# A change to a kernel

A Trainium2 kernel in raw Bass. Each change is traced through the code before it is run; then its result is given, and at the end why.

## The inputs

From the reference program:

~~~python
D_MODEL = 1024
BATCH = 1
SEQ = 1024
DEPTH = 1
DEC_BATCH = 1
DEC_SEQ = 32
PAST_LEN = 2048
CHUNK = 64
Q_BLOCK = 128
EPS = 1e-6
SB_HEADS = 8
SB_DIM = 64
SB_W = SB_HEADS * SB_DIM
MLA_HEADS = 8
MLA_NOPE = 64
MLA_ROPE = 32
MLA_V = 64
Q_RANK = 384
KV_RANK = 256
ROPE_THETA = 10000.0
MLA_W = MLA_HEADS * MLA_V
MIX_W = SB_W + MLA_W
SPLITS = (SB_W, 2 * SB_W, 3 * SB_W, 3 * SB_W + Q_RANK, 3 * SB_W + Q_RANK + KV_RANK)
IN_COLS = 3 * SB_W + Q_RANK + KV_RANK + MLA_ROPE
N_GROUPS = 4
EXP_PER_GROUP = 8
N_EXPERTS = N_GROUPS * EXP_PER_GROUP
TOP_K = 2
D_EXPERT = 256
kernel_name = 'streaming_hybrid_sb_mla_hmoe'
_drawn_inputs = setup_inputs
def setup_inputs(seed: int = 0) -> dict:
    key = jax.random.key(seed)
    ks = iter(jax.random.split(key, 48))
    f32 = jnp.float32
    def nrm(shape, scale=1.0):
        return jax.random.normal(next(ks), shape, f32) * scale
    def gain(n):
        return 1.0 + nrm((DEPTH, n), 0.05)
    D = D_MODEL
    return {
        'x_prompt': nrm((BATCH, SEQ, D)),
        'x_sample': nrm((DEC_BATCH, DEC_SEQ, D)),
        'cache_sb_k': nrm((DEPTH, DEC_BATCH, PAST_LEN, SB_HEADS, SB_DIM)),
        'cache_sb_v': nrm((DEPTH, DEC_BATCH, PAST_LEN, SB_HEADS, SB_DIM)),
        'cache_mla_ckv': nrm((DEPTH, DEC_BATCH, PAST_LEN, KV_RANK)),
        'cache_mla_kpe': nrm((DEPTH, DEC_BATCH, PAST_LEN, MLA_ROPE)),
        'c_prompt': nrm((BATCH, D)),
        'c_sample': nrm((DEC_BATCH, D)),
        'w_ada': nrm((DEPTH, D, 6 * D), 0.5 * D ** -0.5),
        'b_ada': nrm((DEPTH, 6 * D), 0.02),
        'g_mix': gain(D),
        'w_in': nrm((DEPTH, D, IN_COLS), D ** -0.5),
        'g_sb_q': gain(SB_DIM),
        'g_sb_k': gain(SB_DIM),
        'g_qa': gain(Q_RANK),
        'w_qb': nrm((DEPTH, Q_RANK, MLA_HEADS * (MLA_NOPE + MLA_ROPE)), Q_RANK ** -0.5),
        'g_kva': gain(KV_RANK),
        'w_kvb': nrm((DEPTH, KV_RANK, MLA_HEADS * (MLA_NOPE + MLA_V)), KV_RANK ** -0.5),
        'g_mq_nope': gain(MLA_NOPE),
        'g_mk_nope': gain(MLA_NOPE),
        'g_mq_pe': gain(MLA_ROPE),
        'g_mk_pe': gain(MLA_ROPE),
        'w_out': nrm((DEPTH, MIX_W, D), MIX_W ** -0.5),
        'g_ffn': gain(D),
        'w_rg': nrm((DEPTH, D, N_GROUPS), D ** -0.5),
        'b_rg': nrm((DEPTH, N_GROUPS), 0.01),
        'w_re': nrm((DEPTH, D, N_EXPERTS), D ** -0.5),
        'b_re': nrm((DEPTH, N_EXPERTS), 0.01),
        'w_gate': nrm((DEPTH, N_EXPERTS, D, D_EXPERT), D ** -0.5),
        'w_up': nrm((DEPTH, N_EXPERTS, D, D_EXPERT), D ** -0.5),
        'w_down': nrm((DEPTH, N_EXPERTS, D_EXPERT, D), D_EXPERT ** -0.5),
    }
def setup_inputs(seed=0):
    import zlib
    import numpy as np
    out = dict(_drawn_inputs(seed))
    spreads = {}
    factors = {'cache_sb_k': 5.928,
     'cache_mla_ckv': 5.691,
     'cache_mla_kpe': 8.0,
     'g_sb_q': 8.0,
     'g_qa': 8.0,
     'w_qb': 2.675,
     'g_mq_nope': 8.0,
     'g_mk_nope': 8.0,
     'g_mq_pe': 8.0,
     'g_ffn': 3.109,
     'b_rg': 8.0,
     'b_re': 8.0}
    for name, (base, spread) in spreads.items():
        noise = np.random.default_rng([zlib.crc32(name.encode()), seed]).standard_normal(out[name].shape)
        drawn = base * np.exp(spread * noise) if base else spread * noise
        out[name] = __import__('jax').numpy.asarray(drawn.astype(out[name].dtype))
    for name, factor in factors.items():
        out[name] = (out[name] * factor).astype(out[name].dtype)
    return out
~~~

## The kernel

This version passes the check below. Parts that the changes do not touch are left out, as marked.

~~~python
from contextlib import ExitStack
import numpy as np
import concourse.bass as bass
from concourse import mybir
F32 = mybir.dt.float32
BF16 = mybir.dt.bfloat16
U32 = mybir.dt.uint32
I32 = mybir.dt.int32
ALU = mybir.AluOpType
ACT = mybir.ActivationFunctionType
AX = mybir.AxisListType
P = 128
D = 1024
KD = D // P
SEQ, DEC, PAST = 1024, 32, 2048
PT = SEQ // P
NT = PT + 1
# ... lines 18 to 28 left out
NG, EPG, NE, DE = 4, 8, 32, 256
# ... lines 30 to 49 left out
        self.engine, self.sem, self.base, self.n, self.total = engine, sem, 0, 0, 0
# ... lines 51 to 76 left out
def load_queries(nc, g, sp, t):
    b, rows = t % 2, slice(t * P, (t + 1) * P)
    sp.dma_start(g.q_s[:, b], g.qs_dram[:, :, rows].rearrange("a p t -> p a t")).then_inc(g.q_in[b], 16)
    sp.dma_start(g.q_m[:, b], g.qm_dram[:, :, rows].rearrange("h p t -> p h t")).then_inc(g.q_in[b], 16)
def tile_of_queries(nc, g, t):
    return nc.gpsimd.tensor_copy(g.q_tile[:, t % 2, :, 0:P // 2],
                                 g.ident[MK:MKT, MK + t:MK + t + 1].unsqueeze(2).broadcast_to([PT_ROWS, MH, P // 2]))
def load_keys(nc, g, sp, t):
    b, rows = t % 2, slice(t * P, (t + 1) * P)
    sp.dma_start(g.keys[:, :, rows], g.ks_dram[:, :, rows].rearrange("a p t -> p a t")).then_inc(g.q_in[b], 16)
# ... lines 87 to 90 left out
def phase_a(nc, io, g):
    with ExitStack() as stack:
# ... lines 93 to 119 left out
        def _(sp):
# ... lines 121 to 134 left out
        def _(pool):
            step = Steps(pool, pool_step)
            step(nc.gpsimd.memset(g.ident[:], 0.0))
            step(nc.gpsimd.affine_select(out=g.ident[:], in_=g.ident[:], compare_op=ALU.not_equal, fill=1.0,
# ... lines 139 to 144 left out
            own = g.ident[MK:MKT, MK:MKT].unsqueeze(2).broadcast_to([PT_ROWS, PT_ROWS, P // 2])
# ... lines 146 to 148 left out
            step(nc.gpsimd.memset(g.tri[:], 1.0))
            step(nc.gpsimd.memset(g.ones[:], 1.0))
            step(nc.gpsimd.affine_select(out=g.tri[:], in_=g.tri[:], compare_op=ALU.is_gt, fill=0.0,
                                         base=0, pattern=[[1, P]], channel_multiplier=-1))
        @block.scalar
        def _(act):
# ... lines 155 to 166 left out
        def _(pe):
            pe.wait_ge(const_ready, 1)
            pe.wait_ge(vec_in, 16 * len(VEC))
            nc.tensor.transpose(ps_vec[:, 0:80], vrows[:], g.ident[0:80, 0:80]).then_inc(vec_t, 1)
# ... lines 171 to 186 left out
            for k in range(KD):
                end = nc.tensor.transpose(g.U[k // 4][:, (k % 4) * P:(k % 4) * P + P], g.x[:, k * P:(k + 1) * P],
                                          g.ident[:])
# ... lines 190 to 193 left out
            for t in range(CT):
                end = nc.tensor.transpose(ps_mod[:, t * P:(t + 1) * P], mod_row[:, t * P:(t + 1) * P], g.ident[:])
            end.then_inc(mod_mm, 1)
        @block.vector
        def _(dve):
# ... lines 199 to 210 left out
            nc.vector.tensor_copy(g.rows[:], ps_row[:, 0:ROWW]).then_inc(row_done, 1)
            dve.wait_ge(row_done, 1)
            for name in ("g_mq_nope", "g_mq_pe"):
                part = g.rows[:, slice(*ROWS[name])]
# ... lines 215 to 220 left out
            for j in range(BLOCKS):
                at = j * CT
                nc.vector.tensor_tensor(g.modT[:, at:at + CT, :],
                                        ps_mod[:].rearrange("p (t c) -> p t c", t=CT)[:, :, 32 * j:32 * j + 2],
                                        g.vecT[:, at:at + CT].unsqueeze(2).broadcast_to([P, CT, 2]),
# ... lines 226 to 228 left out
            step(nc.vector.scalar_tensor_tensor(g.scale_a[:], g.modT[:, 8:16, :], 1.0,
                                                g.vecT[:, a:b].unsqueeze(2).broadcast_to([P, KD, 2]),
                                                ALU.add, ALU.mult))
def phase_b(nc, io, g):
    with ExitStack() as stack:
# ... lines 234 to 253 left out
        TA, TB, X = (m.ps(n, [P, 512]) for n in ("b_TA", "b_TB", "b_X"))
# ... lines 255 to 263 left out
        row = {n: g.rows[:, a:b] for n, (a, b) in ROWS.items()}
# ... lines 265 to 268 left out
        def tiles(engine, body, steps=None):
# ... lines 270 to 285 left out
        def _(sp):
# ... lines 287 to 337 left out
            for t in range(2):
                rows = slice(t * P, (t + 1) * P)
                sp.dma_start(g.cc[:, t], io["cache_mla_ckv"][rows, :]).then_inc(g.cc_in[t], 16)
                sp.dma_start(g.kc[:, t], io["cache_sb_k"][rows, :]).then_inc(g.kc_in[t], 16)
# ... lines 342 to 346 left out
        def _(pe):
            in_lat, in_q, in_k, in_v = g.w_in_loaded
            def transposes(dst, src, w, n, T, sem, wait):
                for s, v in wait:
                    pe.wait_ge(s, v)
                for j in range(n):
                    end = nc.tensor.transpose(dst[0:w, j * P:j * P + T], src(j), g.ident[0:T, 0:T])
                end.then_inc(sem, 1)
            def hT_of(i):
                T = width(i)
                pe.wait_ge(xn_done, i + 1)
                for k in range(KD):
                    end = nc.tensor.transpose(U[k // 4][:, (k % 4) * P:(k % 4) * P + T],
                                               x[0:T, k * P:(k + 1) * P], g.ident[0:T, 0:T])
# ... lines 361 to 371 left out
            def back(i, part):
                T = width(i)
                if part == 0:
# ... lines 375 to 378 left out
                    transposes(X, lambda j: qf[0:T, j, :], MK, 4, T, r2, [(kv_evac, i + 1)])
                elif part == 1:
                    transposes(TA, lambda j: qf[0:T, 4 + j, :], MK, 4, T, r3, [(e0, i + 1)])
                    transposes(TB, lambda j: kf[0:T, j, :], MK, 4, T, r4, [(e1, i + 1)])
                    transposes(X, lambda j: kf[0:T, 4 + j, :], MK, 4, T, r5, [(e2, i + 1)])
            def body(i):
# ... lines 385 to 406 left out
                for j in range(QR // P):
                    nc.tensor.transpose(TA[:, j * P:j * P + T], qlat[0:T, j * P:(j + 1) * P], g.ident[0:T, 0:T])
                for j in range(KR // P):
                    end = nc.tensor.transpose(TB[:, j * P:j * P + T], ckv[0:T, j * P:(j + 1) * P],
                                               g.ident[0:T, 0:T])
# ... lines 412 to 434 left out
                for c, dst in enumerate((X, TB)):
# ... lines 436 to 440 left out
            def sample():
                turn = lambda dst, src: nc.tensor.transpose(dst, src, g.ident[0:src.shape[0], 0:src.shape[0]])
# ... lines 443 to 498 left out
        def _(act):
# ... lines 500 to 506 left out
            def back(i, parts=(0, 1)):
                T = width(i)
                cols = bass.ds(i * P, T)
                if 0 in parts:
# ... lines 511 to 518 left out
                    nc.scalar.activation(qmT[:, 0:4, 0:T], X[0:MK, :].rearrange("p (j t) -> p j t", t=P)[:, :, 0:T],
                                         ACT.Copy).then_inc(e2, 1)
                if 1 in parts:
# ... lines 522 to 526 left out
                    nc.scalar.activation(g.kT_m[:, 4:8, cols],
                                         X[0:MK, :].rearrange("p (j t) -> p j t", t=P)[:, :, 0:T],
                                         ACT.Copy).then_inc(e5, 1)
            def body(i):
# ... lines 531 to 566 left out
                for c, src in enumerate((X, TB)):
# ... lines 568 to 615 left out
        def _(dve):
# ... lines 617 to 625 left out
            def hT_of(i):
                T, b = width(i), 1 if last(i) else 0
                dve.wait_ge(ht_mm, i + 1)
                for k in range(KD):
                    dst, src = hT[:, k, 0:T], U[k // 4][:, (k % 4) * P:(k % 4) * P + T]
                    if last(i):
                        dst = hT[:, k, :].rearrange("p (r t) -> p r t", t=DEC)
                        src = src.unsqueeze(1).broadcast_to([P, P // DEC, DEC])
# ... lines 634 to 655 left out
            def spread(ap, heads, width, T):
                return ap.unsqueeze(2).broadcast_to([T, heads, width])
            def body(i):
# ... lines 659 to 685 left out
                nc.vector.tensor_reduce(sth[0:T, 0:16], sq[0:T, :].rearrange("p (h d) -> p h d", d=SBD), AX.X,
# ... lines 687 to 690 left out
                for a, name in ((0, "g_sb_q"), (SBH, "g_sb_k")):
                    end = nc.vector.tensor_tensor(
                        qk[0:T, a:a + SBH, :], qk[0:T, a:a + SBH, :],
                        row[name][0:T].unsqueeze(1).broadcast_to([T, SBH, SBD]), ALU.mult)
# ... lines 695 to 701 left out
                nc.vector.tensor_reduce(sth[0:T, 0:8], sqh[:, :, 0:NOPE], AX.X, ALU.add)
                step(nc.vector.tensor_reduce(sth[0:T, 16:24], sqh[:, :, NOPE:], AX.X, ALU.add))
# ... lines 704 to 706 left out
                step(nc.vector.tensor_reduce(sth[0:T, 8:16], kn, AX.X, ALU.add))
# ... lines 708 to 718 left out
                gain = lambda name, w: row[name][0:T].unsqueeze(1).broadcast_to([T, MH, w])
                nc.vector.tensor_tensor(qf[0:T, :, 0:NOPE], qf[0:T, :, 0:NOPE], gain("g_mq_nope", NOPE), ALU.mult)
                nc.vector.tensor_tensor(kf[0:T, :, 0:NOPE], kf[0:T, :, 0:NOPE], gain("g_mk_nope", NOPE), ALU.mult)
                nc.vector.tensor_copy(kf[0:T, :, NOPE:],
                                      kpe[0:T, ROPE:2 * ROPE].unsqueeze(1).broadcast_to([T, MH, ROPE]))
                step(nc.vector.tensor_tensor(qf[0:T, :, NOPE:], qf[0:T, :, NOPE:], gain("g_mq_pe", ROPE), ALU.mult))
                half = ROPE // 2
                for a, b in ((0, half), (half, 0)):
                    end = nc.vector.tensor_tensor(
                        rot[0:T, :, a:a + half], qf[0:T, :, NOPE + b:NOPE + b + half],
                        rope_s(i, T)[:, a:a + half].unsqueeze(1).broadcast_to([T, MH, half]), ALU.mult)
                step(end)
                step(nc.vector.tensor_tensor(qf[0:T, :, NOPE:], qf[0:T, :, NOPE:],
                                             rope_c(i, T).unsqueeze(1).broadcast_to([T, MH, ROPE]), ALU.mult))
                nc.vector.tensor_tensor(qf[0:T, :, NOPE:], qf[0:T, :, NOPE:], rot[0:T], ALU.add
                                        ).then_inc(mla_norm, 1)
            def sample():
# ... lines 736 to 759 left out
                nc.vector.tensor_reduce(sth[:, 0:4], sq[:, 0:2 * PAIR].rearrange("p (h d) -> p h d", d=SBD), AX.X,
# ... lines 761 to 765 left out
                for a, name in ((0, "g_sb_q"), (2, "g_sb_k")):
                    end = nc.vector.tensor_tensor(heads[:, a:a + 2], heads[:, a:a + 2],
                                                  row[name].unsqueeze(1).broadcast_to([P, 2, SBD]), ALU.mult)
# ... lines 769 to 776 left out
                nc.vector.tensor_reduce(sth[:, 0:2], qq[:, :, 0:NOPE], AX.X, ALU.add)
                nc.vector.tensor_reduce(sth[:, 4:6], qq[:, :, NOPE:], AX.X, ALU.add)
                step(nc.vector.tensor_reduce(sth[:, 2:4], kk, AX.X, ALU.add))
# ... lines 780 to 784 left out
                gain = lambda name, w: row[name].unsqueeze(1).broadcast_to([P, 2, w])
# ... lines 786 to 793 left out
                for a, b in ((0, half), (half, 0)):
                    nc.vector.tensor_tensor(rot[:, 0:2, a:a + half], qp[:, :, b:b + half],
                                            rope_s(PT, P)[:, a:a + half].unsqueeze(1).broadcast_to([P, 2, half]), ALU.mult)
                step(nc.vector.tensor_copy(k2[:, :, NOPE:], kpe[:, ROPE:2 * ROPE].unsqueeze(1).broadcast_to([P, 2, ROPE])))
                step(nc.vector.tensor_tensor(qp, qp, rope_c(PT, P).unsqueeze(1).broadcast_to([P, 2, ROPE]), ALU.mult))
# ... lines 799 to 808 left out
def phase_cd(nc, io, g):
    with ExitStack() as stack:
# ... lines 811 to 839 left out
        S, M = (m.ps(n, [P, 512]) for n in ("c_S", "c_M"))
        wa_in = g.wa_in
        sum_mm, sum_out, mod_mm, mod_done = m.sems("c_sum_mm c_sum_out c_mod_mm c_mod_done")
        A, B, C, DB, E, F = (m.ps(n, [P, 512]) for n in ("c_A", "c_B", "c_C", "c_D", "c_E", "c_F"))
# ... lines 844 to 852 left out
        gain = g.rows[:, slice(*ROWS["g_mk_nope"])]
        w_nope = g.w_kvb[:].rearrange("p k (h n) -> p k h n", n=NOPE + MV)
        def tiles(engine, parts, steps=None):
            for n in range(PTILES + max(lag for lag, _ in parts)):
# ... lines 857 to 868 left out
        def turned_at(n, t0, cnt):
            if n % 2 == 0:
                return wT[:, t0:t0 + cnt, :]
            return spare[:, t0:t0 + cnt, :] if t0 < PTILES else wT_new.unsqueeze(1)
        @block.sync
        def _(sp):
# ... lines 875 to 877 left out
            def body(t, b, n):
                rows = bass.ds(t * P, P)
                if later(t, 1):
                    sp.wait_ge(t1b, t - 1)
                    sp.dma_start(cc[:, b], io["cache_mla_ckv"][rows, :]).then_inc(cc_in[b], 16)
                    sp.wait_ge(kn_done, t - 1)
                    parts_in(t)
                sp.dma_start(v_s[:, bass.ds(t, 1), :], io["cache_sb_v"][rows, :].unsqueeze(1)).then_inc(v_in, 16)
# ... lines 886 to 888 left out
                if later(t, 1):
                    sp.wait_ge(t1a, t - 1)
                    sp.dma_start(kc[:, b], io["cache_sb_k"][rows, :]).then_inc(kc_in[b], 16)
# ... lines 892 to 910 left out
        def _(pool):
# ... lines 912 to 939 left out
        def _(pe):
            def keys_turned(t, b, n):
# ... lines 942 to 945 left out
                for c, dst in enumerate((DB, E)):
                    for j in range(4):
                        end = nc.tensor.transpose(dst[0:MK, j * P:(j + 1) * P], kf[:, b, 4 * c + j, :], g.ident[:])
# ... lines 949 to 969 left out
            def cached_turned(t, b, n):
# ... lines 971 to 973 left out
                for j in range(4):
                    end = nc.tensor.transpose(A[:, j * P:(j + 1) * P], kc[:, b, j * P:(j + 1) * P], g.ident[:])
                end.then_inc(t1a, 1)
            def latents_turned(t, b, n):
# ... lines 978 to 980 left out
                for j in range(KR // P):
                    end = nc.tensor.transpose(B[:, j * P:(j + 1) * P], cc[:, b, j * P:(j + 1) * P], g.ident[:])
                end.then_inc(t1b, 1)
            def latent_keys(t, b, n):
# ... lines 985 to 987 left out
                for k in range(KR // P):
                    end = nc.tensor.matmul(C[:, :], lhsT=ccT[:, k, :], rhs=w_nope[:, k, :, 0:NOPE],
# ... lines 990 to 1001 left out
            def turned(t, b, n):
# ... lines 1003 to 1008 left out
                for c in range(CT):
                    end = nc.tensor.transpose(M[:, c * P:(c + 1) * P], mod_row[:, c * P:(c + 1) * P], g.ident[:])
# ... lines 1011 to 1016 left out
            def weights_turned(n, a):
# ... lines 1018 to 1021 left out
                for i, (t0, cnt) in enumerate(BATCHES):
# ... lines 1023 to 1027 left out
                    for j in range(cnt):
                        k = keys_of(t0 + j)
                        end = nc.tensor.transpose(dst[0:k, j * P:(j + 1) * P],
                                                  z[:, a, (t0 + j) * P:(t0 + j) * P + k], g.ident[:])
                    end.then_inc(tr, 1)
            def products(n, a):
                O = (C, DB)[n % 2]
# ... lines 1035 to 1052 left out
            def latent_values(a):
# ... lines 1054 to 1056 left out
                for j in range(KR // P):
                    end = nc.tensor.transpose(E[:, j * P:(j + 1) * P], pcn[:, j * P:(j + 1) * P], g.ident[:])
# ... lines 1059 to 1081 left out
        def _(act):
# ... lines 1083 to 1099 left out
            def norm(t, b, n):
# ... lines 1101 to 1103 left out
                nc.scalar.activation(kf[:, b, :, 0:NOPE], C[:, :].rearrange("p (h n) -> p h n", n=NOPE), ACT.Copy
# ... lines 1105 to 1152 left out
        def _(dve):
# ... lines 1154 to 1165 left out
            def norm(t, b, n):
# ... lines 1167 to 1169 left out
                nc.vector.tensor_reduce(ms[:, 0:MH], sq[:], AX.X, ALU.add).then_inc(ms_done, 1)
                dve.wait_ge(pc_in[b], 16 * n + 16)
                nc.vector.tensor_copy(kf[:, b, :, NOPE:], pc[:, b, :].unsqueeze(1).broadcast_to([P, MH, ROPE]))
                dve.wait_ge(rms_done, t + 1)
                step(nc.vector.reciprocal(ms[:, MH:], ms[:, MH:]))
                step(nc.vector.tensor_tensor(f, f, ms[:, MH:].unsqueeze(2).broadcast_to([P, MH, NOPE]), ALU.mult))
                nc.vector.tensor_tensor(f, f, gain.unsqueeze(1).broadcast_to([P, MH, NOPE]), ALU.mult
                                        ).then_inc(kn_done, 1)
            def modulation(t, b, n):
# ... lines 1179 to 1182 left out
                for j in range(BLOCKS):
                    at = 2 * KD * (half + 1) + j * CT
                    nc.vector.tensor_tensor(g.modT[:, at:at + CT, :],
                                            M[:].rearrange("p (t c) -> p t c", t=CT)[:, :, 32 * j:32 * j + 2],
                                            g.vecT[:, at:at + CT].unsqueeze(2).broadcast_to([P, CT, 2]),
                                            ALU.add).then_inc(mod_done, 1)
            def top(t, b=0, n=0, keys=P):
                dve.wait_ge(z_done, t + 1)
                nc.vector.tensor_reduce(tops[:, :, bass.ds(t, 1)], z[:, 2:4, bass.ds(t * P, keys)], AX.X, ALU.max
# ... lines 1192 to 1194 left out
            def largest():
                top(PTILES, keys=DEC)
                dve.wait_ge(top_done, PTILES + 1)
                nc.vector.tensor_reduce(sm[:, 2:4], tops[:], AX.X, ALU.max, negate=True).then_inc(mx_done, 1)
# ... lines 1199 to 1214 left out
            def latents_shared(a):
# ... lines 1216 to 1221 left out
                nc.vector.tensor_scalar(pcn[:], (C, DB)[n][:, 0:256], sm[:, 2 + a:3 + a], None, ALU.mult
# ... lines 1223 to 1227 left out
            def sticks_out(a):
                dve.wait_ge(pv, a + 3)
                for j in range(ROWG):
                    h = a * ROWG + j
                    end = nc.vector.tensor_copy(o_s[:, h * SBD:(h + 1) * SBD], (C, DB)[a][j * DEC:(j + 1) * DEC, 0:SBD])
# ... lines 1233 to 1251 left out
            step(nc.vector.tensor_tensor(g.scale_m[:], g.scale_m[:],
                                         g.vecT[:, a:b].unsqueeze(2).broadcast_to([P, KD, 2]), ALU.mult))
def phase_e(nc, io, g):
    with ExitStack() as stack:
# ... lines 1256 to 1267 left out
        T = [m.ps(n, [P, 512]) for n in ("e_TA", "e_TB", "e_TC")]
# ... lines 1269 to 1295 left out
        def _(sp):
# ... lines 1297 to 1308 left out
        def _(pool):
# ... lines 1310 to 1346 left out
        def _(pe):
# ... lines 1348 to 1384 left out
            def sticks_turned(n):
                for i, blocks in enumerate(fills(n)):
# ... lines 1387 to 1389 left out
                    for s, (hh, j) in enumerate(blocks):
                        end = nc.tensor.transpose(T[k % BANKS][:, s * P:(s + 1) * P], stick[:, n % 2, hh, j * P:(j + 1) * P],
                                                  g.ident[:])
                    end.then_inc(ts_mm, 1)
            def latents_turned(n):
                for i, blocks in enumerate(fills(n)):
# ... lines 1396 to 1399 left out
                    for s, (hh, j) in enumerate(blocks):
                        end = nc.tensor.transpose(T[k % BANKS][:, s * P:(s + 1) * P], w[:, hh, at + j * P:at + (j + 1) * P],
                                                  g.ident[:])
# ... lines 1403 to 1434 left out
        def _(act):
# ... lines 1436 to 1482 left out
        def _(dve):
# ... lines 1484 to 1497 left out
            def largest(n, hh):
# ... lines 1499 to 1501 left out
                nc.vector.tensor_reduce(sm[:, n % 2, hh:hh + 1], Z[:, hh, at:at + (t + 1) * P], AX.X, ALU.max, negate=True
# ... lines 1503 to 1522 left out
def phase_fr(nc, io, g):
    with ExitStack() as stack:
# ... lines 1525 to 1530 left out
        rows = m.sb("f_rows", [P, 3, 2, D])
# ... lines 1532 to 1545 left out
        idx = m.sb("f_idx", [P, NE])
        first_row = m.sb("f_first_row", [P, NE])
        lg = m.sb("f_lg", [P, GW + NE])
        gtop = m.sb("f_gtop", [P, 8])
        gat = m.sb("f_gat", [P, 8], U32)
        etop = m.sb("f_etop", [P, 8])
        eat = m.sb("f_eat", [P, 8], U32)
        top = m.sb("f_top", [P, 2, 2])
        eq = m.sb("f_eq", [P, NE])
        og = m.sb("f_og", [P, NG])
        ex = m.sb("f_ex", [P, 2, NG])
        masked = m.sb("f_masked", [P, NE])
        pick = m.sb("f_pick", [P, 2, 2, NE])
        both = m.sb("f_both", [P, 2, NE])
        cum = m.sb("f_cum", [P, NT + 1, NE])
        at = m.sb("f_at", [P, 2])
        dest = m.sb("f_dest", [P, 2, 2], U32)
        soft = m.sb("f_soft", [P, 2, 3])
        pair = m.sb("f_pair", [P, NT, 2, 2], U32)
        count = m.sb("f_count", [P, NE])
        cmax = m.sb("f_cmax", [1, 1])
        key = m.sb("f_key", [P, NE])
        own = m.sb("f_own", [NE, 1])
        rank = m.sb("f_rank", [NE, 1])
        free = m.sb("f_free", [NE, 1])
        base = m.sb("f_base", [NE, 1])
        spot = m.sb("f_spot", [NE, NE])
        keyi = m.sb("f_keyi", [1, NE], I32)
        orderf = m.sb("f_orderf", [1, NE])
        second_half = m.sb("f_second_half", [1, NE])
        gsum = m.sb("f_gsum", [P, NG])
        gkey = m.sb("f_gkey", [P, NG, NG])
        grank = m.sb("f_grank", [P, NG])
        ei = m.sb("f_ei", [NE, 1], I32)
        C = [m.ps(f"f_C{b}", [P, D]) for b in range(2)]
        B = m.ps("f_B", [P, D])
        R = m.ps("f_R", [P, 512])
        K = m.ps("f_K", [P, 512])
        w_in = g.wo_in
        x_in = m.sems("f_x_in0 f_x_in1")
        st_x2 = m.sems("f_st_x0 f_st_x1")
        listed = m.sems("f_listed0 f_listed1")
        (r_in, z_out, row_mm, row_act, row_dve, oT_mm, oT_done, pr_mm, x2_done, ssq, rms, h2_done,
         h2T_mm, h2T_done, rt_mm, lg_done, diff, soft_done, both_done, rank_mm, dest_done, st_h2, dve_step,
         pool_step, pad_done, sorted_done, pr_half, x2_half, sq_half, h2_half, h2T_half_mm, h2T_half) = m.sems(
            "f_r_in f_z_out f_row_mm f_row_act f_row_dve f_oT_mm f_oT_done f_pr_mm f_x2_done f_ssq "
            "f_rms f_h2_done f_h2T_mm f_h2T_done f_rt_mm f_lg_done f_diff f_soft_done f_both_done f_rank_mm "
            "f_dest_done f_st_h2 f_dve_step f_pool_step f_pad_done f_sorted_done "
            "f_pr_half f_x2_half f_sq_half f_h2_half f_h2T_half_mm f_h2T_half")
        END = NT - 1
        HALVES = (slice(0, D // 2), slice(D // 2, D))
        SIDE = 1 << 16
        block = stack.enter_context(nc.Block())
        def tile(n):
            i = ORDER[n]
            return i, DEC if i == PT else P, int(i == PT)
        SPREADS = [(rows[:, 0, 0, :], g.modT[:, 16:24, 0]), (rows[:, 1, 0, :], g.scale_m[:, :, 0]),
                   (rows[:, 2, 0, :], g.modT[:, 24:32, 0]), (rows[:, 0, 1, :], g.modT[:, 16:24, 1]),
                   (rows[:, 1, 1, :], g.scale_m[:, :, 1]), (rows[:, 2, 1, :], g.modT[:, 24:32, 1]),
                   (g.gate_m[:, 0, :], g.modT[:, 40:48, 0]), (g.gate_m[:, 1, :], g.modT[:, 40:48, 1])]
        BANKS = [B, C[1], B, C[1], B, C[1], C[1], B]
        @block.sync
        def _(sp):
            def rows_in(n):
                i, T, side = tile(n)
                if n >= 2:
                    sp.wait_ge(x2_done, n - 1)
                src = io["x_sample"] if side else io["x_prompt"][i * P:(i + 1) * P, :]
                sp.dma_start(xr[0:T, n % 2], src).then_inc(x_in[n % 2], 16)
            rows_in(0)
            rows_in(1)
            sp.dma_start(wr[:, :, 0:NG], io["w_rg"].rearrange("(k p) n -> p k n", p=P)).then_inc(r_in, 16)
            sp.dma_start(wr[:, :, GW:], io["w_re"].rearrange("(k p) n -> p k n", p=P)).then_inc(r_in, 16)
            sp.wait_ge(pad_done, 1)
            sp.dma_start(g.list_dram.rearrange("(p n) o -> p n o", p=P), pad[:]).then_inc(z_out, 16)
            for n in range(NT):
                i, T, side = tile(n)
                sp.wait_ge(x2_done, n + 1)
# ... lines 1624 to 1644 left out
        def _(pool):
# ... lines 1646 to 1653 left out
            for n in range(NT):
                i, T, side = tile(n)
                pool.wait_ge(dest_done, n + 1)
# ... lines 1657 to 1662 left out
        def _(pe):
            def spread(s):
                _, col = SPREADS[s]
# ... lines 1666 to 1668 left out
                for k in range(KD):
                    end = nc.tensor.transpose(BANKS[s][:, k * P:(k + 1) * P],
                                              col[:, k:k + 1].broadcast_to([P, P]), g.ident[:])
                end.then_inc(row_mm, 1)
            def sample_turned():
                for k in range(KD):
                    end = nc.tensor.transpose(K[:, k * DEC:(k + 1) * DEC], o[0:DEC, k * P:(k + 1) * P],
                                              g.ident[0:DEC, 0:DEC])
                end.then_inc(oT_mm, 1)
            def project(n, c, ks):
                i, T, side = tile(n)
                for k in ks:
                    end = nc.tensor.matmul(C[n % 2][:, c * 512:(c + 1) * 512], lhsT=g.oT[:, i, k, :],
                                           rhs=wo[:, k, c * 512:(c + 1) * 512], start=k == 0, stop=k == KD - 1)
                return end
            def sample_projected(n):
                pe.wait_ge(oT_done, 1)
                for k in range(KD):
                    for j in range(4):
                        r = j * DEC
                        end = nc.tensor.matmul(C[n % 2][r:r + DEC, 0:256], lhsT=oT[:, k, :],
                                               rhs=wo[:, k, j * 256:(j + 1) * 256], start=k == 0, stop=k == KD - 1,
                                               tile_position=(0, r))
                return end
            def turned(n):
                i, T, side = tile(n)
                if n == END:
                    pe.wait_ge(h2_half, 1)
                else:
                    pe.wait_ge(h2_done, n + 1)
                if n:
                    pe.wait_ge(h2T_done, n)
                else:
                    pe.wait_ge(row_dve, 4)
                    pe.wait_ge(row_act, 4)
                for k in range(KD):
                    if n == END and k == KD // 2:
                        end.then_inc(h2T_half_mm, 1)
                        pe.wait_ge(h2_done, n + 1)
                    end = nc.tensor.transpose(B[:, k * P:k * P + T], h2[0:T, k * P:(k + 1) * P], g.ident[0:T, 0:T])
                end.then_inc(h2T_mm, 1)
            def routed(n):
                i, T, side = tile(n)
                if n == END:
                    pe.wait_ge(h2T_half, 1)
                else:
                    pe.wait_ge(h2T_done, n + 1)
                if n:
                    pe.wait_ge(lg_done, n)
                else:
                    pe.wait_ge(r_in, 32)
                for k in range(KD):
                    if n == END and k == KD // 2:
                        pe.wait_ge(h2T_done, n + 1)
                    end = nc.tensor.matmul(R[0:T, 0:GW + NE], lhsT=h2T[:, k, 0:T], rhs=wr[:, k, :],
                                           start=k == 0, stop=k == KD - 1)
                end.then_inc(rt_mm, 1)
            def ranked(n):
# ... lines 1727 to 1738 stand in the diff
            for n in range(NT + 2):
                if n < NT:
                    i, T, side = tile(n)
                    if n >= 2:
                        pe.wait_ge(x2_done, n - 1)
                    if side:
                        pe.wait_ge(row_dve, 4)
                        sample_projected(n).then_inc(pr_mm, 1)
                    else:
                        if n == 0:
                            pe.wait_ge(w_in[0], 16)
                        end = project(n, 0, range(KD))
                        if n == END:
                            end.then_inc(pr_half, 1)
                        if n == 0:
                            spread(2)
                            spread(3)
                            pe.wait_ge(w_in[1], 16)
                        project(n, 1, range(4))
# ... lines 1758 to 1763 stand in the diff
                    project(n, 1, range(4, KD)).then_inc(pr_mm, 1)
                    if n == 0:
                        spread(6)
                        spread(7)
                if 1 <= n <= NT:
                    routed(n - 1)
                if n >= 2:
# ... lines 1771 to 1778 stand in the diff
                act.wait_ge(row_mm, s + 1)
                nc.scalar.activation(SPREADS[s][0], BANKS[s][:], ACT.Copy).then_inc(row_act, 1)
            def sample_out():
                act.wait_ge(oT_mm, 1)
                nc.scalar.activation(oT[:], K[:, 0:KD * DEC].rearrange("p (k t) -> p k t", t=DEC), ACT.Copy
                                     ).then_inc(oT_done, 1)
            def h2_out(n):
                i, T, side = tile(n)
                if n == END:
                    act.wait_ge(h2T_half_mm, 1)
                else:
                    act.wait_ge(h2T_mm, n + 1)
                if n:
                    act.wait_ge(rt_mm, n)
                if n == END:
                    for done, k in ((h2T_half, 0), (h2T_done, KD // 2)):
                        if k:
                            act.wait_ge(h2T_mm, n + 1)
                        nc.scalar.activation(h2T[:, k:k + KD // 2, :],
                                             B[:, k * P:(k + KD // 2) * P].rearrange("p (k t) -> p k t", t=P), ACT.Copy
                                             ).then_inc(done, 1)
                    return
                nc.scalar.activation(h2T[:, :, 0:T], B[:].rearrange("p (k t) -> p k t", t=P)[:, :, 0:T], ACT.Copy
                                     ).then_inc(h2T_done, 1)
            def norm_halves(n):
                b = n % 2
                act.wait_ge(x2_half, 1)
                act.wait_ge(h2_done, n - 1)
                nc.scalar.activation(junk[:, HALVES[0]], x2[:, b, HALVES[0]], ACT.Square, scale=D ** -0.5,
                                     accum_out=half_st[:, 0:1]).then_inc(sq_half, 1)
                act.wait_ge(sq_half, 1)
                nc.scalar.activation(half_st[:, 1:2], half_st[:, 0:1], ACT.Identity, bias=g.eps[:]).then_inc(sq_half, 1)
                act.wait_ge(x2_done, n + 1)
                nc.scalar.activation(junk[:, HALVES[1]], x2[:, b, HALVES[1]], ACT.Square, scale=D ** -0.5,
                                     accum_out=st[:, b, 0:1]).then_inc(ssq, 1)
# ... lines 1814 to 1816 left out
            def norm(n):
                i, T, side = tile(n)
                act.wait_ge(x2_done, n + 1)
# ... lines 1820 to 1826 left out
            def exponents(n):
# ... lines 1828 to 1834 left out
                if n < END - 1:
# ... lines 1836 to 1841 left out
            for n in range(NT + 1):
                if n:
                    h2_out(n - 1)
                if n < END:
                    norm(n)
                elif n == END:
                    norm_halves(n)
                else:
                    exponents(END - 1)
                if n and n != END:
                    exponents(n - 1)
        @block.vector
        def _(dve):
# ... lines 1855 to 1859 left out
            def constants():
# ... lines 1861 to 1869 left out
                step(V.tensor_copy(bias[:, 0:NG], g.rows[:, slice(*ROWS["b_rg"])]))
                step(V.tensor_copy(bias[:, GW:], g.rows[:, slice(*ROWS["b_re"])]))
                step(V.tensor_scalar(first_row[:], idx[:], float(REGION), None, ALU.mult))
                step(V.memset(cum[:, 0, :], 0.0))
                step(V.tensor_copy(cum[0:1, 0, :], first_row[0:1, :]))
# ... lines 1875 to 1885 left out
            def residual(n):
                i, T, side = tile(n)
                b = n % 2
                if n == END:
                    dve.wait_ge(st_x2[b], 16 * (n // 2))
                    dve.wait_ge(x_in[b], 16 * (n // 2) + 16)
                    for sem, value, done, cols in ((pr_half, 1, x2_half, HALVES[0]), (pr_mm, n + 1, x2_done, HALVES[1])):
                        dve.wait_ge(sem, value)
                        step(V.tensor_tensor(x2[:, b, cols], C[b][:, cols], rows[:, 0, 0, cols], ALU.mult))
# ... lines 1895 to 1899 left out
                if side:
                    for j in range(4):
                        end = V.tensor_copy(x2[0:T, b, j * 256:(j + 1) * 256], C[b][j * DEC:(j + 1) * DEC, 0:256])
                    step(end)
                    step(V.tensor_tensor(x2[0:T, b], x2[0:T, b], rows[0:T, 0, 1, :], ALU.mult))
                else:
                    step(V.tensor_tensor(x2[:, b], C[b][:], rows[:, 0, 0, :], ALU.mult))
                dve.wait_ge(x_in[b], 16 * (n // 2) + 16)
                V.tensor_tensor(x2[0:T, b], x2[0:T, b], xr[0:T, b], ALU.add).then_inc(x2_done, 1)
            def normed(n):
# ... lines 1910 to 1916 left out
                if n == END:
                    for done, cols in ((h2_half, HALVES[0]), (h2_done, HALVES[1])):
                        step(V.scalar_tensor_tensor(h2[:, cols], x2[:, b, cols], st[:, b, 2:3], rows[:, 1, 0, cols],
                                                    ALU.mult, ALU.mult))
                        V.tensor_tensor(h2[:, cols], h2[:, cols], rows[:, 2, 0, cols], ALU.add).then_inc(done, 1)
                    return
                step(V.scalar_tensor_tensor(h2[0:T], x2[0:T, b], st[0:T, b, 2:3], rows[0:T, 1, side, :],
                                            ALU.mult, ALU.mult))
                V.tensor_tensor(h2[0:T], h2[0:T], rows[0:T, 2, side, :], ALU.add).then_inc(h2_done, 1)
            def picked(n):
                i, T, side = tile(n)
                b = n % 2
                dve.wait_ge(rt_mm, n + 1)
                if n:
                    dve.wait_ge(soft_done, n)
                V.tensor_tensor(lg[0:T], R[0:T, 0:GW + NE], bias[0:T], ALU.add).then_inc(lg_done, 1)
                dve.wait_ge(lg_done, n + 1)
                step(V.max(gtop[0:T], lg[0:T, 0:GW]))
                step(V.max_index(gat[0:T], gtop[0:T], lg[0:T, 0:GW]))
                step(V.tensor_tensor(og[0:T], idx[0:T, 0:NG], gat[0:T, 0:1].broadcast_to([T, NG]), ALU.is_equal))
                step(V.tensor_scalar(og[0:T], og[0:T], -NEG, NEG, ALU.mult, ALU.add))
                step(V.tensor_tensor(masked[0:T].rearrange("p (a e) -> p a e", e=EPG),
                                     lg[0:T, GW:].rearrange("p (a e) -> p a e", e=EPG),
                                     og[0:T].unsqueeze(2).broadcast_to([T, NG, EPG]), ALU.add))
                step(V.max(etop[0:T], masked[0:T]))
                step(V.max_index(eat[0:T], etop[0:T], masked[0:T]))
                step(V.tensor_scalar(top[0:T, b, 0:1], gtop[0:T, 0:1], -1.0, None, ALU.mult))
                V.tensor_tensor(top[0:T, b, 1:2], etop[0:T, 1:2], etop[0:T, 0:1], ALU.subtract).then_inc(diff, 1)
                dve.wait_ge(diff, n + 1)
                step(V.tensor_tensor(pick[0:T, b], idx[0:T].unsqueeze(1).broadcast_to([T, 2, NE]),
                                     eat[0:T, 0:2].unsqueeze(2).broadcast_to([T, 2, NE]), ALU.is_equal))
                step(V.tensor_tensor(both[0:T, b], pick[0:T, b, 0, :], pick[0:T, b, 1, :], ALU.add))
                if T < P:
                    step(V.tensor_copy(cum[:, n + 1, :], cum[:, n, :]))
                V.tensor_tensor(cum[0:T, n + 1, :], cum[0:T, n, :], both[0:T, b], ALU.add).then_inc(both_done, 1)
            def placed(n):
                i, T, side = tile(n)
                b = n % 2
                dve.wait_ge(soft_done, n + 1)
                weight = pair[0:T, i, :, 1].bitcast(F32)
                step(V.tensor_scalar(soft[0:T, b, 2:3], soft[0:T, b, 1:2], 1.0, soft[0:T, b, 0:1],
                                     ALU.add, ALU.mult))
                step(V.reciprocal(weight[:, 0:1], soft[0:T, b, 2:3]))
# ... lines 1960 to 1966 stand in the diff
                V.tensor_copy(dest[0:T, b, :], at[0:T]).then_inc(dest_done, 1)
            spread_out(0)
            constants()
            for s in range(2, len(SPREADS), 2):
                spread_out(s)
            for n in range(NT + 2):
                if n < NT:
                    residual(n)
                    if n >= 2:
                        placed(n - 2)
                    normed(n)
                if 1 <= n <= NT:
                    picked(n - 1)
                if n >= NT:
                    placed(n - 2)
            dve.wait_ge(rank_mm, NT + 1)
            step(V.tensor_tensor(count[:], R[:, 2 * NE:3 * NE], first_row[:], ALU.subtract))
            groups = lambda ap: ap.rearrange("p (a e) -> p a e", e=EPG)
            step(V.tensor_reduce(gsum[:], groups(count[:]), AX.X, ALU.add))
            step(V.scalar_tensor_tensor(gsum[:], gsum[:], float(NG), idx[:, 0:NG], ALU.mult, ALU.add))
            step(V.tensor_tensor(gkey[:], gsum[:].unsqueeze(1).broadcast_to([P, NG, NG]),
                                 gsum[:].unsqueeze(2).broadcast_to([P, NG, NG]), ALU.is_gt))
            step(V.tensor_reduce(grank[:], gkey[:], AX.X, ALU.add))
            step(V.scalar_tensor_tensor(grank[:], grank[:], -float(NG - 1), grank[:], ALU.add, ALU.mult))
            step(V.scalar_tensor_tensor(key[:], count[:], float(NE), idx[:], ALU.mult, ALU.add))
            sortable = groups(key[:])[:, :, 1:]
            step(V.scalar_tensor_tensor(sortable, grank[:].unsqueeze(2).broadcast_to([P, NG, EPG - 1]), -SIDE / 2.0, sortable,
                                        ALU.mult, ALU.add))
            step(V.tensor_tensor(eq[0:NE], key[0:NE], g.ident[0:NE, 0:NE], ALU.mult))
            step(V.tensor_reduce(own[:], eq[0:NE], AX.X, ALU.add))
            others = eq[0:NE, 0:NE - FIXED]
            step(V.tensor_scalar(others.rearrange("p (a e) -> p a e", a=NG), groups(key[0:NE])[:, :, 1:], own[:], None,
                                 ALU.is_gt))
            step(V.tensor_reduce(rank[:], others, AX.X, ALU.add))
            step(V.tensor_scalar(rank[:], rank[:], free[:], base[:], ALU.mult, ALU.add))
            V.tensor_scalar(spot[:], idx[0:NE], rank[:], None, ALU.is_equal).then_inc(sorted_done, 1)
# ... lines 2003 to 2011 left out
            step(V.tensor_reduce(cmax[:], orderf[:], AX.X, ALU.max))
# ... lines 2013 to 2036 left out
def phase_g(nc, io, g):
    with ExitStack() as stack:
# ... lines 2039 to 2047 left out
        for b in range(NB):
            for p, _, _, _ in blocks[b]:
# ... lines 2050 to 2071 left out
        X = m.ps("g_X", [P, D])
# ... lines 2073 to 2084 left out
        def long_lists(engine, body, with_expert=False):
# ... lines 2086 to 2099 left out
        def scatter(rows, li, sem):
            nc.gpsimd.indirect_dma_start(out=io["y"][:, :], in_=rows, in_offset=None,
# ... lines 2102 to 2108 left out
        def transposes(r):
            rows = xg[r][:].rearrange("p (c k) -> p k c", k=KD)
            for k in range(KD):
                end = nc.tensor.transpose(X[:, k * P:(k + 1) * P], rows[:, k, :], g.ident[:])
# ... lines 2113 to 2120 left out
        def hid_transposes():
            cols = hid[:].rearrange("p (c k) -> p k c", k=FT)
            for k in range(FT):
                end = nc.tensor.transpose(H[:, k * P:(k + 1) * P], cols[:, k, :], g.ident[:])
# ... lines 2125 to 2136 left out
        def slots_of(b):
            unit = min(n for _, _, n, _ in blocks[b])
            return [place[p] for p, _, n, _ in blocks[b] for _ in range(n // unit)]
        @block.sync
        def _(sp):
# ... lines 2142 to 2167 left out
        def _(pool):
# ... lines 2169 to 2187 left out
                    results_out(s - LAG)
            def long_body(e, row, n):
                pool.wait_ge(l_free, n + 1)
                pool.sem_inc(started, 1)
                nc.gpsimd.dma_start(l_li[:], g.list_dram[bass.ds(e * REGION + row, P), :]).then_inc(l_ix, 16)
                pool.wait_ge(l_ix, n * 16 + 16)
                pool.sem_inc(started, 1)
                gather(0, l_li, l_xg)
                pool.wait_ge(l_y, n + 1)
                pool.sem_inc(started, 1)
                scatter(y[:, 0, :], l_li, l_st)
            long_lists(pool, long_body, True)
        @block.tensor
        def _(pe):
            def first_products(b):
                for p, _, _, _ in blocks[b]:
                    pe.wait_ge(wgu_in[place[p]], 32 * nth[p] + 32)
                pe.wait_ge(xT_done, b + 1)
                if b:
                    pe.wait_ge(hid_done, b)
                gate_up(b % 2, slots_of(b)).then_inc(gu_mm, 1)
            def rows_turned(b):
                pe.wait_ge(xg_in[b % ROWSETS], 16 * (b // ROWSETS) + 16)
                if b:
                    pe.wait_ge(xT_done, b)
                transposes(b % ROWSETS).then_inc(xT_mm, 1)
            def second_products(b):
                for p, _, _, _ in blocks[b]:
                    pe.wait_ge(wd_in[place[p]], 16 * nth[p] + 16)
                pe.wait_ge(hT_done, b + 1)
                if b >= 2:
                    pe.wait_ge(y_done, b - 1)
                down(b % 2, slots_of(b)).then_inc(dn_mm, 1)
            def hidden_turned(b):
                pe.wait_ge(hid_done, b + 1)
# ... lines 2223 to 2228 stand in the diff
                if b < NB:
                    first_products(b)
                if b:
                    second_products(b - 1)
                if b + 2 < NB:
                    rows_turned(b + 2)
                if b < NB:
                    hidden_turned(b)
            def long_body(e, row, n):
                pe.wait_ge(l_xg, n * 16 + 16)
                transposes(0).then_inc(l_xT_mm, 1)
                pe.wait_ge(l_xT, n + 1)
                pe.wait_ge(l_w, n * 48 + 48)
                gate_up(0, [0]).then_inc(l_gu, 1)
                pe.wait_ge(l_hid, n + 1)
                hid_transposes().then_inc(l_hT_mm, 1)
                pe.wait_ge(l_hT, n + 1)
                down(0, [0]).then_inc(l_dn, 1)
            long_lists(pe, long_body)
        @block.scalar
        def _(act):
            def squash():
                return nc.scalar.activation(sig[:], GU[:, 0:DE], ACT.Sigmoid)
            def hidden_out(b):
                return nc.scalar.activation(hT[:, b], H[:, 0:FT * P].rearrange("p (k t) -> p k t", t=P), ACT.Copy)
            AHEAD = 9
            experts = {r: r * EPG for r in range(FIXED)}
            def expert(r):
                if r not in experts:
                    experts[r] = act.value_load(g.order[0:1, r:r + 1], min_val=0, max_val=NE - 1)
                return experts[r]
            def list_in(b):
                for r, row, n, at in blocks[b]:
                    act.dma_start(li[b][at:at + n, :], g.list_dram[bass.ds(expert(r) * REGION + row, n), :]
                                  ).then_inc(li_in[b], 16)
# ... lines 2264 to 2284 left out
        def _(dve):
            step = Steps(dve, dve_step)
            def rows_out(b):
                return nc.vector.tensor_copy(xT[:, b], X[:].rearrange("p (k t) -> p k t", t=P))
# ... lines 2289 to 2296 left out
            def shares(li, mark):
                mark(nc.vector.tensor_scalar(side[:, 0:1], li[:, 0:1], float(SEQ), None, ALU.is_lt))
                mark(nc.vector.tensor_scalar(side[:, 1:2], li[:, 0:1], float(SEQ), None, ALU.is_ge))
                mark(nc.vector.tensor_scalar(share[:], g.gate_m[:, 0, :], side[:, 0:1], None, ALU.mult))
                mark(nc.vector.scalar_tensor_tensor(share[:], g.gate_m[:, 1, :], side[:, 1:2], share[:],
# ... lines 2302 to 2347 left out
def program(nc, io):
    USED.clear()
    g = Shared()
    with ExitStack() as stack:
# ... lines 2352 to 2357 left out
        g.ident = m.sb("ident", [P, P])
        g.tri = m.sb("tri", [P, P])
        g.ones = m.sb("ones", [P, P])
        g.eps = m.sb("eps", [P, 1])
        g.rows = m.sb("rows", [P, ROWW])
# ... lines 2363 to 2424 left out
        g.gate_m = m.sb("gate_m", [P, 2, D])
# ... lines 2426 to 2459 left out
def kernel(**inputs):
# ... lines 2461 to 2479 left out
    for name, shape, _ in outs:
# ... lines 2481 to 2485 left out
    return (y[:SEQ].reshape(1, SEQ, D), y[SEQ:TOK].reshape(1, DEC, D)) + tuple(
        np.asarray(r.results[0][name]).reshape(shape) for name, _, shape in outs)
~~~

## The check

Each version is built for the chip and then run in the instruction-level simulator with its race detector on. The run must end, and the outputs must be finite and agree with the reference within bounds. A version can fail by a data race, a semaphore race, a deadlock, NaN or inf, wrong values, a read of memory that it has not written, or a refusal by the build. The simulator fills memory that was never written with NaN and refuses most reads of bytes that still belong to an earlier tile.

## Change 1, to the kernel above

~~~diff
--- before.py
+++ after.py
@@ -1727,12 +1727,16 @@
                 i, T, side = tile(n)
                 pe.wait_ge(both_done, n + 1)
                 if n:
-                    pe.wait_ge(dest_done, n)
+                    pe.wait_ge(dest_done, max(n - 1, 1))
                 else:
                     pe.wait_ge(oT_done, 1)
-                nc.tensor.matmul(K[0:T, 0:NE], lhsT=g.tri[0:T, 0:T], rhs=both[0:T, n % 2, :], start=True, stop=False)
-                nc.tensor.matmul(K[0:T, 0:NE], lhsT=g.ones[:, 0:T], rhs=cum[:, n, :], start=False, stop=True
+                here = K[0:T, n % 2 * NE:(n % 2 + 1) * NE]
+                nc.tensor.matmul(here, lhsT=g.tri[0:T, 0:T], rhs=both[0:T, n % 2, :], start=True, stop=False)
+                nc.tensor.matmul(here, lhsT=g.ones[:, 0:T], rhs=cum[:, n, :], start=False, stop=True
                                  ).then_inc(rank_mm, 1)
+            def awake(times):
+                for _ in range(times):
+                    nc.tensor.matmul(C[(END + 1) % 2][:, 0:256], lhsT=g.ident[:], rhs=rows[:, 0, 0, 0:256], start=True, stop=True)
             spread(0)
             spread(1)
             sample_turned()
@@ -1758,6 +1762,11 @@
                         if n == 0:
                             spread(4)
                             spread(5)
+                if n == NT:
+                    pe.wait_ge(x2_done, END)
+                    awake(5)
+                if n == NT + 1:
+                    awake(3)
                 if 1 <= n <= NT:
                     turned(n - 1)
                 if n < NT and not side:
@@ -1771,8 +1780,10 @@
                     ranked(n - 2)
             nc.tensor.matmul(R[:, 2 * NE:3 * NE], lhsT=g.ones[:], rhs=cum[:, NT, :], start=True, stop=True
                              ).then_inc(rank_mm, 1)
+            awake(6)
             pe.wait_ge(sorted_done, 1)
             nc.tensor.matmul(R[0:1, 3 * NE:4 * NE], lhsT=own[:], rhs=spot[:], start=True, stop=True).then_inc(rank_mm, 1)
+            awake(4)
         @block.scalar
         def _(act):
             def spread_out(s):
@@ -1960,7 +1971,7 @@
                 step(V.tensor_tensor(weight[:, 1:2], weight[:, 0:1], soft[0:T, b, 1:2], ALU.mult))
                 dve.wait_ge(rank_mm, n + 1)
                 step(V.tensor_tensor(pick[0:T, b], pick[0:T, b],
-                                     K[0:T, 0:NE].unsqueeze(1).broadcast_to([T, 2, NE]), ALU.mult))
+                                     K[0:T, n % 2 * NE:(n % 2 + 1) * NE].unsqueeze(1).broadcast_to([T, 2, NE]), ALU.mult))
                 step(V.tensor_reduce(at[0:T], pick[0:T, b], AX.X, ALU.add))
                 if n >= 2:
                     dve.wait_ge(listed[b], 32 * (n // 2))
@@ -2223,6 +2234,8 @@
                 if b:
                     pe.wait_ge(hT_done, b)
                 hid_transposes().then_inc(hT_mm, 1)
+            for _ in range(9):
+                nc.tensor.matmul(X[:, 0:256], lhsT=g.ident[:], rhs=g.gate_m[:, 0, 0:256], start=True, stop=True)
             rows_turned(0)
             rows_turned(1)
             for b in range(NB + 1):
~~~

### Trace

1. Hunks in order.
- `ranked(n)`: the wait becomes `dest_done >= max(n - 1, 1)`; the output moves to `here = K[0:T, n % 2 * NE:(n % 2 + 1) * NE]`.
- New `awake(times)`: matmuls of `g.ident` and `rows[:, 0, 0, 0:256]` into `C[(END + 1) % 2][:, 0:256]`, no semaphore.
- PE loop: at `n == NT`, `wait_ge(x2_done, END)` and `awake(5)`; at `n == NT + 1`, `awake(3)`.
- PE tail: `awake(6)` before `wait_ge(sorted_done, 1)`, `awake(4)` after the last `R` matmul.
- `placed(n)`: DVE reads `K` at the same parity columns.
- `phase_g`: nine matmuls into `X[:, 0:256]` from `g.gate_m[:, 0, 0:256]` before `rows_turned(0)`.

2. Constants. `PT = 8`, `NT = 9`, `END = 8`, `NE = 32`. `K = m.ps("f_K", [P, 512])` in fp32 is 2 KiB per partition, exactly one bank. Even tiles use columns 0:32 (bytes 0 to 127), odd tiles 32:64 (bytes 128 to 255). Both slots lie in that one bank. With `T` = 128 all four quadrants are touched, with `T` = 32 quadrant 0.

3. Index agreement. `ranked(n)` writes and `placed(n)` reads the same columns, and `placed(n)` reads after `dve.wait_ge(rank_mm, n + 1)`, incremented on the second matmul of `ranked(n)`. Read after write holds. Slot reuse by address: `ranked(n)` overwrites what `placed(n - 2)` read, and `dest_done >= n - 1` means `placed(n - 2)` has finished. For n = 1 the wait is 1, so `placed(0)` is done. By address the reuse is ordered.

4. Written bits. Each `ranked` starts with `start=True` and closes its group before the next opens. The Trainium skill, "PSUM — Partial Sum Buffer", states that a first matmul clears bits over the bank but leaves data. The other slot's sum is already complete, so its values survive.

5. Question: does `ranked(n)` now write the `K` bank while `placed(n - 1)` reads it? The same page states that two engines on one bank and quadrant collide even at disjoint columns, and that guarding must be by bank and quadrant rather than address. So another wait must order them. `ranked(n)` also waits `both_done >= n + 1`, incremented at the end of `picked(n)`. DVE program order by trip m:
- m = 1: `residual(1)`, `normed(1)`, `picked(0)`
- m = 2: `residual(2)`, `placed(0)`, `normed(2)`, `picked(1)`
- m = 5: `residual(5)`, `placed(3)`, `normed(5)`, `picked(4)`
- m = 8: `residual(8)`, `placed(6)`, `normed(8)`, `picked(7)`
- m = 9: `picked(8)`, `placed(7)`
- m = 10: `placed(8)`

6. Trips up to tile 7. `ranked(n)` needs `picked(n)`, at m = n + 1; `placed(n - 1)` stands earlier in the same trip when n + 1 < 9. The `K` read in `placed` is wrapped in `step(...)`; the body of `Steps` is left out, but the following `tensor_reduce` reads its result. The page gives VectorE's queue as strict FIFO. So for n = 2..7 `both_done >= n + 1` comes after the `K` read of `placed(n - 1)`. In the other direction, `placed(n)` reads only after `rank_mm >= n + 1`. These trips are ordered.

7. Last tile, n = 8. PE issues `ranked(8)` at trip 10, with waits `both_done >= 9` and `dest_done >= max(7, 1) = 7`. `dest_done` reached 7 with `placed(6)` at m = 8. `both_done` reaches 9 at the end of `picked(8)` at m = 9. In that trip the order is reversed: `if n >= NT: placed(n - 2)` puts `placed(7)` after `picked(8)`. The other PE work of trip 10 is `awake(3)`, with no wait; `turned` and `routed` are skipped since 10 > NT. `placed(7)` waits `soft_done >= 8` and `rank_mm >= 8`, the latter given by `ranked(7)` at PE trip 9. It then reads `K[0:T, 32:64]`, while `ranked(8)` writes `K[0:T, 0:32]`. Neither waits for the other: `rank_mm >= 9` is first asked by `placed(8)`, and `dest_done >= 8`, the removed wait, is no longer asked before the write. Both are released by the end of `picked(8)`. Whatever `ORDER` gives for `T`, both touch quadrant 0 of one bank. This is a TensorE write and a VectorE read in one bank with nothing ordering them.

8. `awake` target. `(END + 1) % 2 = 1`, so `C[1][:, 0:256]`, first bank of `C[1]`. Last reader: `residual(7)` (b = 1), whose final add increments `x2_done` to 8. `pe.wait_ge(x2_done, END)` is 8, so that read is done. `residual(8)` reads `C[0]`, other banks. Earlier readers of `C[1]` through `BANKS` are covered by `row_dve >= 4` and `row_act >= 4` in `turned(0)`. No printed line reads `C[1]` afterwards. This closes on `x2_done`.

9. `awake` operands. `g.ident` and `rows` are SBUF tensors of the default dtype, K = 128, 256 output columns, within a bank. `rows[:, 0, 0, :]` is `SPREADS[0]`, written by DVE `spread_out(0)` before `residual(0)` and covered for PE by `row_dve >= 4`. Later uses are reads. No new deadlock: `x2_done >= 8` was reached at DVE trip 7, and `residual(7)` needs only `pr_mm` from PE trip 7.

10. Tail. The count matmul into `R[:, 64:96]` follows `ranked(8)`, which used to carry `dest_done >= 8`. The DVE readers of `R` in `picked(8)` precede `both_done` = 9, so `R` stays ordered. `awake(6)` and `awake(4)` write only `C[1]` and carry no increment. `awake(4)` is the last printed PE work of the phase; the lines that end the block are left out.

11. `phase_g` matmuls. `g.gate_m[:, 0, :]` is `SPREADS[6]`, written in `phase_fr`; `g.gate_m` is persistent, and `shares` only reads it. The output `X[:, 0:256]` is overwritten by `transposes(0)`. The Trainium skill, "TensorE: Matmul & The Clock Gate", states that matmuls start and end in program order, and a transpose is a matmul. DVE `rows_out` presumably reads `X` behind `xT_mm`; those wait lines are left out. Whether `X` overlaps banks of the previous phase depends on the phase boundary, also left out.

12. Weighing. Values, operands, space and waits elsewhere close on printed lines. The one open fault is step 7: `ranked(8)` writing `K[:, 0:32]` and `placed(7)` reading `K[:, 32:64]` in one bank and quadrant, unordered on every schedule and close in time. The addresses are disjoint, so a detector that tracks bytes only would miss it, but the check counts bank conflicts as races. The forecast is a data race, a PSUM bank conflict on `K` at the last tile of `phase_fr`.

Verdict before the run: it fails with a data race (chance of passing: 17 in 100).

### Result

The version failed with a data race.

~~~text
PsumBankConflict: PSUM bank conflict (core 0): DVE READ(f_K) and the earlier PE WRITE(f_K) both use PSUM bank 7, partitions 0-31, and nothing orders them: the earlier instruction is PE instruction #3382 and engine DVE is only synchronized with PE instructions through #3377.
Prior Instruction I-7235 :  PE Matmult out=[dt.float32@f_K_set:[[512, 128], [1, 32]]] in=[dt.float32@f_cum_set+256:[[320, 128], [1, 32]], dt.float32@ones_set:[[128, 128], [1, 128]]] start_tensor_calc=False stop_tensor_calc=True tile_size=(128, 128) tile_position=(0, 0)  update:S[f_rank_mm]++1
Current Instruction I-7913 : DVE TensorTensor wait:S[f_rank_mm]>=8 out=[dt.float32@f_pick_set+64:[[128, 128], [1, 64]]] in=[dt.float32@f_pick_set+64:[[128, 128], [1, 64]], dt.float32@f_K_set+32:[[512, 128], [0, 2], [1, 32]]] op=AluOpType.mult  update:S[f_dve_step]++1
~~~

## Trying a fix

Step 7 found it: `f_cum_set+256` is `cum[:, 8, :]`, so PE #3382 is `ranked(8)`; the DVE read of `f_K_set+32` after `f_rank_mm>=8` is `placed(7)`. The last tile must again wait for `dest_done >= 8`; no spare bank exists.

~~~diff
--- before.py
+++ after.py
@@ -1728,5 +1728,5 @@
                 pe.wait_ge(both_done, n + 1)
                 if n:
-                    pe.wait_ge(dest_done, max(n - 1, 1))
+                    pe.wait_ge(dest_done, n if n == END else max(n - 1, 1))
                 else:
                     pe.wait_ge(oT_done, 1)
~~~

`placed(7)` reads `K` before it raises `dest_done` to 8, so `ranked(8)` now writes afterwards. Tiles 1 to 7 stay ordered by `both_done`. No cycle arises: `placed(7)` needs only `ranked(7)`, issued a PE trip earlier. The remaining risk is a second fault behind this one, in `awake` on `C[1]` or at the left-out boundary into `phase_g`; the printed waits make both unlikely. Chance of passing: 90 in 100.

The patched version passed the check.

The run confirms that the wait closes the conflict, on the simulator alone; no chip ran it. It orders `placed(7)` before `ranked(8)`, giving up that overlap. For tiles 1 to 7 the looser wait frees nothing: `both_done` already follows `placed(n - 1)`. With the old wait back on the last tile, the two column slots of `K` give no overlap at all. "no spare bank exists" holds only in that all eight banks are allocated (four to `C`, two to `B`, one each to `R` and `K`): no printed line reads `C[1]` after `residual(7)`, and `awake` writes only its first bank, so its second bank stands idle for the last tile. "needs only `ranked(7)`" omits `soft_done >= 8` and `listed[1] >= 96`. The `phase_g` boundary rests on left-out lines.

## Why change 1 failed

The Trainium skill, "PSUM — Partial Sum Buffer", gives the rule: two engines on one bank and quadrant collide even at disjoint columns. Before the change, `dest_done >= n`, 8 for the last tile, kept these two accesses apart. On a chip, an overlap in time would raise `PSUM_COLLISION` and could corrupt the ranks read (not run).

The trace in hindsight. Step 7 decided it, with the pair, columns and semaphore values. Step 9 is false in "`residual(7)` needs only `pr_mm`": the printed code also waits `x_in[1] >= 16 * (7 // 2) + 16` = 64, and its `pr_mm` wait stands in left-out lines. The result settles step 12's doubt: the detector reports bank conflicts at disjoint addresses. It also gives `T` = 128 for tiles 7 and 8. Steps 6 (`Steps`), 8 and 9 (the `spread_out` call sites or bodies), 10 (block end) and 11 (`rows_out` waits, phase boundary) rested on left-out lines. The `awake` calls and the `phase_g` matmuls remain in the patched version.

To carry over. When a wait is loosened because a PSUM result now alternates between column slots, check whether the slots share a bank and quadrant. Run the epilogue trips by hand, where the reader's order on its engine can differ from the steady state.
